# A change to a kernel

A Trainium2 kernel in raw Bass. Each change is traced through the code before it is run; then its result is given, and at the end why.

## The inputs

From the reference program:

~~~python
D_MODEL = 1024
BATCH = 1
SEQ = 256
DEPTH = 1
HEAD_DIM = 64
N_DIFF_HEADS = D_MODEL // 2 // (2 * HEAD_DIM)
DIFF_WIDTH = N_DIFF_HEADS * 2 * HEAD_DIM
N_DIL_HEADS = D_MODEL // 2 // HEAD_DIM
DIL_WIDTH = N_DIL_HEADS * HEAD_DIM
MIX_WIDTH = DIFF_WIDTH + DIL_WIDTH
DIL_PATTERNS = ((128, 1), (512, 4), (2048, 16))
N_BUCKETS = 32
REL_MAX_DIST = 1024
Q_BLOCK = 128
N_EXPERTS = 16
EC_K = 2
D_FF = 256 * ((8 * D_MODEL // 3 + 255) // 256)
NORM_EPS = 1e-6
SUBLN_EPS = 1e-5
NEG = -1e30
DEPTH_2 = 2
GRID_W = 64
CTX_LEN = 256
N_MIXERS = 3
ROPE_THETA = 10000.0
LN_EPS = 1e-5
RMS_EPS = 1e-6
D_FF_2 = 4 * D_MODEL
MLA_HEADS = 8
MLA_Q_RANK = 512
MLA_KV_RANK = 256
MLA_NOPE = 128
MLA_ROPE = 64
MLA_V = 128
NA_HEADS = 16
NA_HEAD_DIM = D_MODEL // NA_HEADS
NA_WIN_ROWS = 8
NA_WIN_COLS = 16
GQA_HEAD_DIM = 128
GQA_Q_HEADS = D_MODEL // GQA_HEAD_DIM
GQA_KV_HEADS = GQA_Q_HEADS // 4
GQA_GROUP = GQA_Q_HEADS // GQA_KV_HEADS
_drawn_inputs = setup_inputs
def setup_inputs(seed=0):
    out = dict(first_inputs(seed))
    for name, value in second_inputs(seed + 1).items():
        if name != "x":
            out[name + "_2"] = value
    return out
def setup_inputs(seed=0):
    import zlib
    import numpy as np
    out = dict(_drawn_inputs(seed))
    spreads = {}
    factors = {'lam_q1': 3.134,
     'lam_q2': 8.0,
     'subln_g': 4.225,
     'norm2_g': 3.586,
     'norm_f_g': 2.85,
     'mla_q_norm_2': 8.0,
     'mla_kv_norm_2': 8.0,
     'na_b_qkv_2': 8.0,
     'na_rpb_2': 8.0}
    for name, (base, spread) in spreads.items():
        noise = np.random.default_rng([zlib.crc32(name.encode()), seed]).standard_normal(out[name].shape)
        drawn = base * np.exp(spread * noise) if base else spread * noise
        out[name] = __import__('jax').numpy.asarray(drawn.astype(out[name].dtype))
    for name, factor in factors.items():
        out[name] = (out[name] * factor).astype(out[name].dtype)
    return out
~~~

## The kernel

This version passes the check below. Parts that the changes do not touch are left out, as marked.

~~~python
from contextlib import ExitStack
import numpy as np
import concourse.bass as bass
from concourse import mybir
F32 = mybir.dt.float32
ALU = mybir.AluOpType
ACT = mybir.ActivationFunctionType
AX = mybir.AxisListType
P = 128
D = 1024
KC = D // P
S = 256
NT = S // P
HD = 64
# ... lines 15 to 19 left out
D_FF = 2816
FCH = D_FF // P
D_FF2 = 4096
MLA_HEADS, Q_RANK, KV_RANK, NOPE, ROPE = 8, 512, 256, 128, 64
# ... lines 24 to 35 left out
C_ID, C_FLIP, C_MASK, C_ROPE, C_IOTA, C_ALL = 0, 128, 256, 512, 768, 800
# ... lines 37 to 62 left out
class Steps:
    def __init__(self, sem, names):
        self.sem, self.names, self.done = sem, list(names), 0
# ... lines 66 to 71 left out
class Count:
    def __init__(self, sem):
        self.sem, self.n = sem, 0
    def take(self, k):
        self.n += k
        return self.n - k
class Job:
    def __init__(self, mms, evac, on, last_of=()):
        self.mms, self.evac, self.on, self.last_of = mms, evac, on, last_of
def build(nc, A):
    ctx = ExitStack()
    with nc.Block(no_gpsimd_drain=True) as block, ctx:
        def sem(name):
            return ctx.enter_context(nc.semaphore(name))
        def sb(name, shape, on=None):
            return (on or ctx).enter_context(nc.sbuf_tensor(name, [P] + list(shape), F32))
        ps = ctx.enter_context(nc.psum_tensor("ps", [P, 8, 512], F32))
        ring = sb("ring", [SLOTS, SLOT])
# ... lines 90 to 93 left out
        small = sb("small", [64])
        zeros = sb("zeros", [P])
        cx = sb("cx", [NT, D])
        kTc = sb("kTc", [KC, S])
        kpeTc = sb("kpeTc", [S])
        vac = sb("vac", [NT, D])
        e_own = sem("moe_own")
        scp = sb("scp", [KC, 32])
        ident = cst[:, C_ID:C_ID + P]
        flip = cst[:, C_FLIP:C_FLIP + P]
        slot_loaded = [sem(f"slot{i}_loaded") for i in range(SLOTS)]
        job_done = Count(sem("job_done"))
        job_act = Count(sem("job_act_evac"))
        job_dve = Count(sem("job_dve_evac"))
        score_done = Count(sem("score_done"))
        max_done = Count(sem("max_done"))
        exp_done = Count(sem("exp_done"))
        probT_done = Count(sem("probT_done"))
        probT_sb = Count(sem("probT_sb"))
        pv_done = Count(sem("pv_done"))
        out_done = Count(sem("out_done"))
        ada_done = Count(sem("ada_done"))
        mlp_used = Count(sem("mlp_piece_used"))
        turned_sums = Count(sem("mlp_turned_sums"))
        weight_sums = Count(sem("mlp_weight_sums"))
        first_done = Count(sem("mlp_first_done"))
# ... lines 120 to 125 stand in the diff
        loads = [0] * SLOTS
        arrival = {}
        fed = [0]
        def plan(src, cols):
            n = len(pieces)
            pieces.append((src, cols))
# ... lines 132 to 134 left out
        class Loop:
            def __init__(self, srcs, turns):
# ... lines 137 to 145 left out
            def arrived(self, pe, m, i):
                pe.wait_ge(slot_loaded[(self.n0 + i) % SLOTS], m * (16 * len(self.srcs) // SLOTS) + arrival[self.n0 + i])
                return self.n0 + i
# ... lines 149 to 189 left out
        def arrived(pe, n):
            pe.wait_ge(slot_loaded[n % SLOTS], arrival[n])
        class Run:
            def __init__(self, jobs, banks=(0, 1, 2, 3)):
# ... lines 194 to 205 left out
            def finished(self, eng):
                for on, s in (("act", job_act), ("dve", job_dve)):
                    if self.count[on]:
                        eng.wait_ge(s.sem, self.first[on] + self.count[on])
# ... lines 210 to 232 left out
        class Pass(Run):
            def __init__(self, jobs, banks, per, used=None):
                super().__init__(jobs, banks)
                self.per, self.used = per, used
# ... lines 237 to 266 left out
            def __init__(self, y, dst, scale, bias, banks=(0, 1, 2, 3)):
                jobs = []
                for c in range(KC):
                    ev, on = turn(c // 2, dst(c), scale(c), bias(c))
                    jobs.append(Job([], ev, on))
                super().__init__(jobs, banks, 2)
                self.y = y
            def pe(self, pe, normed):
                for t in range(NT):
                    normed(pe, t)
                    for c in range(KC):
                        last = nc.tensor.transpose(self.part(c)[:, t * P:t * P + P], self.y[:, t, c * P:(c + 1) * P], ident)
                        if t == NT - 1:
                            last.then_inc(job_done.sem, 1)
# ... lines 281 to 307 left out
        class Attention:
            def __init__(self, name, units, probs, probsT, fill=None, bank=0):
                self.units, self.probs, self.probsT, self.fill = units, probs, probsT, fill
                self.bank = bank
                n = len(units)
                self.b = {k: c.take(n) for k, c in (("s", score_done), ("m", max_done), ("e", exp_done),
                                                    ("t", probT_done), ("ts", probT_sb), ("pv", pv_done),
                                                    ("o", out_done))}
                self.scaled = 0
            def finished(self, eng):
                eng.wait_ge(out_done.sem, self.b["o"] + len(self.units))
            def pe(self, pe):
                for _ in self.pe_units(pe):
                    pass
            def pe_units(self, pe):
                def scores(u):
                    if u >= 2:
                        pe.wait_ge(exp_done.sem, self.b["e"] + u - 1)
                    for lo, hi, lhsT, rhs, start, stop in self.units[u]["scores"]:
                        last = nc.tensor.matmul(ps[:, self.bank + u % 2, lo:hi], lhsT, rhs, start=start, stop=stop,
                                                skip_group_check=True)
                    last.then_inc(score_done.sem, 1)
# ... lines 330 to 364 left out
            def act(self, act):
                for _ in self.act_units(act):
                    pass
# ... lines 368 to 381 left out
            def dve(self, dve, own, tally):
                for _ in self.dve_units(dve, own, tally):
                    pass
            def dve_units(self, dve, own, tally):
# ... lines 386 to 408 left out
                for u, unit in enumerate(self.units):
                    if u + 1 < len(self.units):
                        top(u + 1)
                    nt = unit["nt"]
# ... lines 413 to 417 left out
                    sums = small[:, 8 + 2 * (u % 4):8 + 2 * (u % 4) + nt]
# ... lines 419 to 425 left out
                        nc.vector.tensor_scalar(inv, inv, unit["minus"], None, ALU.mult).then_inc(own, 1)
# ... lines 427 to 432 left out
        class PairAttention:
            PROBS, TURNS = 3, 3
            def __init__(self, name, units, pairs, probs, probsT, evac):
                self.units, self.pairs, self.probs, self.probsT, self.evac = units, pairs, probs, probsT, evac
                self.per = len(units) // len(pairs)
                self.scored, self.top, self.exped, self.inverse, self.scaled, self.turned, self.copied, self.valued, self.out = \
                    (sem(f"{name}_{n}") for n in ("scored", "top", "exp", "inverse", "scaled", "turned", "copied",
                                                  "valued", "out"))
            def finished(self, eng):
                eng.wait_ge(self.out, len(self.pairs))
            def column(self, kind, u, b):
                at = 8 * kind + 2 * (u % 4) + b
                return small[:, at:at + 1]
            def pe(self, pe):
                last_u = len(self.units) - 1
                def scores(u):
                    if u >= 2:
                        pe.wait_ge(self.top, 2 * (u - 1))
                    for b, lo, hi, lhsT, rhs, start, stop in self.units[u]["scores"]:
                        last = nc.tensor.matmul(ps[:, 2 * (u % 2) + b, lo:hi], lhsT, rhs, start=start, stop=stop,
                                                skip_group_check=True)
                    last.then_inc(self.scored, 1)
                def turn_over(u):
                    for b in range(2):
                        i = 2 * u + b
                        pe.wait_ge(self.scaled, i + 1)
                        if i >= self.TURNS:
                            pe.wait_ge(self.copied, i - self.TURNS + 1)
# ... lines 461 to 463 left out
                        last.then_inc(self.turned, 1)
                def times_values(j):
                    pe.wait_ge(self.copied, 2 * self.per * (j + 1))
# ... lines 467 to 471 left out
                    last.then_inc(self.valued, 1)
# ... lines 473 to 481 left out
            def copy(self, act, u, b):
                i = 2 * u + b
                act.wait_ge(self.turned, i + 1)
                j, t = divmod(u, self.per)
                if j >= 2:
                    act.wait_ge(self.valued, j - 1)
# ... lines 488 to 490 left out
            def act(self, act):
                for u in range(len(self.units) + 1):
                    if u < len(self.units):
                        for b in range(2):
                            probs = self.probs[:, u % self.PROBS, b, :]
                            act.wait_ge(self.top, 2 * u + b + 1)
                            if u >= 4:
                                act.wait_ge(self.inverse, 2 * (u - 4) + b + 1)
                            nc.scalar.activation(probs, probs, ACT.Exp, bias=self.column(0, u, b), scale=-1.0,
                                                 accum_out=self.column(1, u, b)).then_inc(self.exped, 1)
                    if u >= 1:
                        for b in range(2):
                            self.copy(act, u - 1, b).then_inc(self.copied, 1)
            def dve(self, dve):
                for u in range(len(self.units) + 1):
                    if u < len(self.units):
                        dve.wait_ge(self.scored, u + 1)
                        for b in range(2):
                            if u >= self.PROBS:
                                dve.wait_ge(self.turned, 2 * (u - self.PROBS) + b + 1)
                            nc.vector.tensor_tensor_reduce(self.probs[:, u % self.PROBS, b, :], ps[:, 2 * (u % 2) + b, :],
                                                           self.units[u]["table"](b), -1.0, 0.0, ALU.add, ALU.min,
                                                           self.column(0, u, b)).then_inc(self.top, 1)
                        for b in range(2):
                            probs = self.probs[:, u % self.PROBS, b, :]
                            dve.wait_ge(self.exped, 2 * u + b + 1)
                            nc.vector.reciprocal(self.column(2, u, b), self.column(1, u, b)).then_inc(self.inverse, 1)
                            dve.wait_ge(self.inverse, 2 * u + b + 1)
                            nc.vector.tensor_scalar(probs, probs, self.column(2, u, b), None, ALU.mult).then_inc(self.scaled, 1)
                    if u >= self.per + 1 and (u - 1) % self.per == 0:
                        self.result(dve, (u - 1) // self.per - 1)
                self.result(dve, len(self.pairs) - 1)
# ... lines 523 to 528 stand in the diff
                self.scored, self.top, self.exped, self.inverse, self.scaled, self.turned, self.copied, self.valued, self.out = \
                    (sem(f"a1_{n}") for n in ("scored", "top", "exp", "inverse", "scaled", "turned", "copied", "valued", "out"))
                self.turns, n = [], 0
                for unit in units:
                    sides = range(1) if unit["lam"] is not None else range(2)
                    self.turns.append([n + b for b in sides])
                    n += len(sides)
            def finished(self, eng):
                eng.wait_ge(self.out, len(self.units))
            def columns(self, kind, u, lo=0, n=4):
                at = 12 * kind + 4 * (u % 3) + lo
                return small[:, at:at + n]
            def pe(self, pe):
                def scores(u):
                    if u >= 1:
                        pe.wait_ge(self.top, 4 * u)
                    q, k = self.units[u]["qk"]
                    for t in range(NT):
                        for b in range(2):
                            rows = slice(HD * b, HD * b + HD)
                            last = nc.tensor.matmul(ps[:, b, t * S:t * S + S], qkT[rows, q, t * P:(t + 1) * P], qkT[rows, k, :],
                                                    start=True, stop=True, skip_group_check=True)
                    last.then_inc(self.scored, 1)
                def turn_over(u):
                    for b, i in enumerate(self.turns[u]):
                        pe.wait_ge(self.scaled, 4 * u + (4 if len(self.turns[u]) == 1 else 2 * b + 2))
                        if i >= 2:
                            pe.wait_ge(self.copied, i - 1)
# ... lines 557 to 561 left out
                        last.then_inc(self.turned, 1)
                def times_values(u):
                    pe.wait_ge(self.copied, self.turns[u][-1] + 1)
                    if u >= 2:
                        pe.wait_ge(self.out, u - 1)
                    for out, lhsT, rhs, start, stop in self.units[u]["values"](ps[:, 4 + u % 2, 0:S], self.probsT[u % 2]):
                        last = nc.tensor.matmul(out, lhsT, rhs, start=start, stop=stop, skip_group_check=True)
                    last.then_inc(self.valued, 1)
# ... lines 570 to 580 left out
            def act(self, act, between):
                n = len(self.units)
                for u in range(n + 1):
                    if u < n:
                        for b in range(2):
                            for t in range(NT):
                                probs = self.probs[u % 3][:, b, t * S:t * S + S]
                                act.wait_ge(self.top, 4 * u + 2 * b + t + 1)
                                if u >= 3:
                                    act.wait_ge(self.inverse, u - 2)
                                nc.scalar.activation(probs, probs, ACT.Exp, bias=self.columns(0, u, 2 * b + t, 1), scale=-1.0,
                                                     accum_out=self.columns(1, u, 2 * b + t, 1)).then_inc(self.exped, 1)
                    if u >= 1:
                        for b, i in enumerate(self.turns[u - 1]):
                            act.wait_ge(self.turned, i + 1)
                            if u >= 3:
                                act.wait_ge(self.valued, u - 2)
# ... lines 598 to 634 left out
            def result(self, dve, u):
                dve.wait_ge(self.valued, u + 1)
                self.units[u]["evac"](ps[:, 4 + u % 2, 0:S]).then_inc(self.out, 1)
        dve_own = sem("dve_own")
        dve_count = [0]
        def link(dve, ins):
            dve_count[0] += 1
            ins.then_inc(dve_own, 1)
            dve.wait_ge(dve_own, dve_count[0])
        def view(tile, a, b):
            return tile[:, :, :].rearrange("p k s -> p (k s)")[:, 0:a * b].rearrange("p (a b) -> p a b", a=a)
# ... lines 646 to 666 left out
        def ln_dve(dve, acts, dves, y, gain, shift, stats, which=""):
# ... lines 668 to 711 left out
        def ln_act(act, acts, dves, which=""):
# ... lines 713 to 750 left out
        def plan_square(w, rows=3):
# ... lines 752 to 778 left out
        hT = sb("hT", [KC, S], first)
# ... lines 780 to 783 left out
        probs = sb("probs", [2, 512], early)
        probsT = sb("probsT", [2, 512], early)
# ... lines 786 to 943 left out
        units = []
        for hh in range(DIFF_HEADS + DIL_HEADS // 2):
# ... lines 946 to 950 left out
            def values(bank, turned, hh=hh, diff=diff):
                if diff:
                    return [(bank[:, t * P:t * P + P], turned[:, 0, c, t * P:t * P + P], vv[:, c, P * hh:P * hh + P], c == 0, c == 1)
                            for t in range(NT) for c in range(2)]
                return [(bank[32 * n:32 * n + 32, :], vv[:, c, P * hh + 32 * n:P * hh + 32 * n + 32], turned[:, n // 2, c, :],
                         c == 0, c == 1) for c in range(2) for n in range(4)]
# ... lines 957 to 980 left out
        def _(pe):
            run_p.finished(pe)
            run_pv.finished(pe)
            att1.pe(pe)
        @block.sync
        def _(sp):
            feed(sp)
        @block.scalar
        def _(act):
            att1.act(act, between)
        @block.vector
        def _(dve):
            dve.wait_ge(win_loaded, 16)
            att1.dve(dve)
# ... lines 995 to 1026 left out
        GROUPS = D_FF2 // (2 * P)
# ... lines 1028 to 1031 left out
        LEAD, PAIRS = 6, GROUPS // 4
# ... lines 1033 to 1059 left out
        pairs = Loop(pair_srcs, PAIRS)
# ... lines 1061 to 1064 left out
        ids_x = {}
        plan_mla(ids_x, "dq", "dkv", "uq", "ukv", "o")
        plan_ada(1, 8, SPLIT)
        LATE = 3
# ... lines 1069 to 1104 left out
        work = sb("work", [S], mid)
# ... lines 1106 to 1174 left out
        def _(sp):
            feed(sp)
# ... lines 1177 to 1265 left out
        def modulated(layer, which, s, dst, off=0):
# ... lines 1267 to 1269 left out
        def gate_jobs(layer, which, s, gB, on=None):
# ... lines 1271 to 1296 left out
        class LatentAttention:
            def __init__(self, s, ids, buf, banks):
                self.s, self.buf = s, buf
                name = f"mla{s}"
                hT, qT, cq, ckv, kpe, cqT, ckvT, qpe, qpeT = (buf[k] for k in
                                                              ("hT", "qT", "cq", "ckv", "kpe", "cqT", "ckvT", "qpe", "qpeT"))
                kT, kpeT, va = (kTc, kpeTc, vac) if s else (buf["kT"], buf["kpeT"], buf["va"])
# ... lines 1304 to 1342 left out
                for hh in range(MLA_HEADS):
                    mms = [((P, 0, S), slot(ids["ukv"][k], 2 * D)[:, 256 * hh:256 * hh + P], ckvT[:, k, :], k == 0, k == 1,
                            False, ids["ukv"][k]) for k in range(2)]
                    ev, on = turn(hh, kT[:, hh, :], None, None, S)
                    jobs.append(Job(mms, ev, on))
                for t in range(NT):
                    for half in range(2):
                        def wv(k, half=half):
                            return slot(ids["ukv"][k], 2 * D).rearrange("p (h f) -> p h f", f=256)[:, 4 * half:4 * half + 4, P:256]
                        mms = [((P, 0, 512), ckvT[:, k, t * P:(t + 1) * P], wv(k), k == 0, k == 1, False, ids["ukv"][k])
                               for k in range(2)]
                        ev, on = turn(half, va[:, t, 512 * half:512 * half + 512])
                        jobs.append(Job(mms, ev, on, ids["ukv"] if (t, half) == (1, 1) else ()))
                self.run_ukv = Run(jobs, banks)
# ... lines 1357 to 1382 stand in the diff
                x1, x2 = (v5[:, :, :, b, :] for b in range(2))
                def tab(n):
                    z = cst[:, C_ROPE + 64 * (2 * table + n):][:, 32 * t:32 * t + 32]
                    return z.rearrange("p (o a f) -> p o a f", o=1, a=2).to_broadcast([P, groups, 2, 16])
                rot = view(self.buf["cqT"], 4, 256)
                def r(i):
                    return rot[:, i, 0:groups * 32].rearrange("p (g a f) -> p g a f", g=groups, a=2)
                for i, (z, n) in enumerate(((x1, 0), (x2, 1), (x1, 1), (x2, 0))):
                    last = nc.vector.tensor_tensor(r(i), z, tab(n), ALU.mult)
                link(dve, last)
                nc.vector.tensor_tensor(x1, r(0), r(1), ALU.subtract)
# ... lines 1394 to 1401 left out
            def act_norm(self, act):
                cq, ckv = self.buf["cq"], self.buf["ckv"]
# ... lines 1404 to 1417 left out
            def dve_norm(self, dve):
                cq, ckv, kpe, v = self.buf["cq"], self.buf["ckv"], self.buf["kpe"], self.v
# ... lines 1420 to 1471 left out
        buf = {"hT": hT, "qT": sb("c_qT", [KC, S], ex), "qpe": sb("c_qpe", [NT, 512], ex), "qpeT": sb("c_qpeT", [4, S], ex)}
# ... lines 1473 to 1480 left out
        lnb = view(pair_buf, 2, D)
# ... lines 1482 to 1485 left out
        lat = LatentAttention(1, ids_c, buf, CB)
# ... lines 1487 to 1525 left out
        e_exp, e_h, e_tr, e_trA, e_trV = (sem(f"moe_{n}") for n in ("exp", "h", "tr", "trA", "trV"))
# ... lines 1527 to 1735 left out
        def _(sp):
            feed(sp)
            pairs.feed(sp)
            feed(sp)
# ... lines 1740 to 1855 left out
        lnb = sb("lnb", [2, D], second)
# ... lines 1857 to 1861 left out
        def _(act):
            act.wait_ge(e_add, N_EXPERTS + 1)
            act.dma_start(lnb[:, 0, :], A["norm_f_g"].partition_broadcast(P)).then_inc(ln_loaded.sem, 16)
            ln_loaded.take(16)
            rms_act(act, af, vf, [x[:, t, :] for t in range(NT)], gB, 0)
        @block.sync
        def _(sp):
            feed(sp)
        @block.vector
        def _(dve):
            link(dve, nc.vector.tensor_tensor(fold[:, 0, :], vcol[:, V_NF:V_NF + 8],
                                              modc[:, 0, 8:16, 0:1].rearrange("p c o -> p (c o)"), ALU.mult))
            rms_dve(dve, af, vf, [(NT, D, 1e-6)], 0)
            for t in range(NT):
                nc.vector.tensor_scalar(x[:, t, :], x[:, t, :], small[:, t:t + 1], None, ALU.mult)\
                  .then_inc(vf.sem, vf(f"x{t}"))
        def mixer_end(name, layer, s, att, o, oT, where, before=None, beside=None, lnb_free=None):
# ... lines 1879 to 1896 left out
            def _(sp):
                feed(sp)
# ... lines 1899 to 1929 left out
            def banks_free(eng):
                run_w.finished(eng)
            def normed(eng, t):
                eng.wait_ge(v.sem, v.at(f"ln_done{t}"))
            return banks_free, normed
        def mlp(name, layer, s, ids, banks_free, input_normed, prefetch=None, beside=None, tail=None, finish=None):
            st = ExitStack()
            hT = sb(f"{name}_hT", [KC, S], st)
# ... lines 1938 to 1944 left out
            run_t = Turned(x, lambda c: hT[:, c, :], lambda c: fold[:, 0, c:c + 1], lambda c: fold[:, 1, c:c + 1])
            a, v = Steps(sem(f"{name}_act"), ["ln_sd0", "ln_sd1"]), Steps(sem(f"{name}_dve"), ["gain"] + ln_names())
            used = mlp_used.take(GROUPS - LATE + 3)
            ln1_loaded = ln_loaded.n
# ... lines 1949 to 1955 stand in the diff
            T = {i + 1: tokens[:, i, :, :] for i in range(4)}
            def weights(g):
                w = slot(ids[1, g], KC * 2 * P).rearrange("p (k f) -> p k f", k=KC)
                rest = ring[:, ids[1, g] % SLOTS, KC * 2 * P:SLOT].rearrange("p (i k f) -> p i k f", i=2, k=4)
                W = {"11": w[:, upper, here], "12": w[:, lower, here], "21": w[:, upper, there], "22": w[:, lower, there]}
                sums = {1: rest[:, 0, :, :], 2: rest[:, 1, :, :], 3: W["21"], 4: fourth[:, :, :]}
                return W, sums
            def value_weights(g):
                w = slot(ids[2, g], 2 * D).rearrange("p (k f) -> p k f", k=2)
                rest = ring[:, ids[2, g] % SLOTS, 2 * D:SLOT].rearrange("p (i f) -> p i f", i=2)
                W = {"11": w[:, 0, 0:512], "12": w[:, 0, 512:1024], "21": w[:, 1, 0:512], "22": w[:, 1, 512:1024]}
                return W, {1: rest[:, 0, :], 2: rest[:, 1, :], 3: W["12"], 4: fourth2[:, g % 2, :]}
            @block.tensor
            def _(pe):
# ... lines 1970 to 1973 left out
                def first(g, turn):
                    W, sums = weights(g)
# ... lines 1976 to 1993 left out
                    if turn:
                        released[ids[1, g]] = (first_done.sem, fb + 2 * g + 2)
                def products(g, turn):
                    A11, A21, A12, A22 = (h1[:, g % 4, fc, t * P:t * P + P] for fc in range(2) for t in range(NT))
                    W, sums = value_weights(g)
                    S1, S2, S3, S4 = (h1_sums[:, g % 2, i, :] for i in range(4))
                    if turn == 0:
                        arrived(pe, ids[2, g])
                        pe.wait_ge(square_done.sem, qb + g + 1)
                        todo = ((4, A11, W["11"]), (5, A12, W["21"]), (7, S3, sums[3]), (6, S2, sums[2]))
                    else:
                        todo = ((1, S1, sums[1]), (2, S4, W["22"]), (3, A22, sums[4]))
# ... lines 2006 to 2011 stand in the diff
                        last.then_inc(mlp_used.sem, 1)
                        released[ids[2, g]] = (mlp_used.sem, used + g + 1)
                def second(g, t, half):
                    if (t, half) == (0, 0):
                        arrived(pe, ids[2, g])
                        pe.wait_ge(square_done.sem, qb + g + 1)
                    if g == SEVEN:
                        pe.wait_ge(folded.sem, ob + 2 * t + half + 1)
                    w2 = slot(ids[2, g], 2 * D).rearrange("p (k f) -> p k f", k=2)
                    for fc in range(2):
                        last = nc.tensor.matmul(ps[:, 4 + 2 * t + half, :], h1[:, g % 4, fc, t * P:(t + 1) * P],
                                                w2[:, fc, 512 * half:512 * half + 512], start=(g == SEVEN and fc == 0),
# ... lines 2024 to 2036 left out
                last.then_inc(mlp_used.sem, 1)
                for half in range(2):
                    for g in range(SEVEN, GROUPS):
                        last = second(g, 1, half)
                    last.then_inc(mlp_used.sem, 1)
                for g in range(SEVEN, GROUPS):
                    released[ids[2, g]] = (mlp_used.sem, used + SEVEN + 3)
                pe.wait_ge(folded.sem, ob + 5)
# ... lines 2045 to 2047 left out
            def _(sp):
                feed(sp)
            @block.scalar
            def _(act):
                load_gate(act, 2 * layer + 1, gB)
                if prefetch:
                    prefetch(act)
                run_t.ev(act, "act")
                act.wait_ge(v.sem, v.at("gain"))
# ... lines 2057 to 2062 stand in the diff
                run_t.finished(dve)
                def minus(out, a, b):
                    return nc.vector.tensor_tensor(out, a, b, ALU.subtract)
                def plus(out, a, b):
                    return nc.vector.tensor_tensor(out, a, b, ALU.add)
                def first_sums(g):
                    arrived(dve, ids[1, g])
                    W, sums = weights(g)
                    plus(sums[1], W["21"], W["22"])
                    minus(sums[3], W["11"], W["21"]).then_inc(weight_sums.sem, 1)
                def second_sum(g):
                    W, sums = weights(g)
                    dve.wait_ge(weight_sums.sem, wsb + 3 * g + 1)
                    minus(sums[2], sums[1], W["11"]).then_inc(weight_sums.sem, 1)
                def last_sum(g):
                    W, sums = weights(g)
                    dve.wait_ge(weight_sums.sem, wsb + 3 * g + 2)
                    minus(sums[4], W["12"], sums[2]).then_inc(weight_sums.sem, 1)
# ... lines 2081 to 2091 left out
                def combine_rest(g):
# ... lines 2093 to 2098 left out
                    if g >= 4:
                        dve.wait_ge(mlp_used.sem, used + g - 3)
# ... lines 2101 to 2103 left out
                def value_operands(g):
                    if g >= 2:
                        dve.wait_ge(mlp_used.sem, used + g - 1)
                    dve.wait_ge(square_done.sem, qb + g + 1)
                    A11, A21, A12, A22 = (h1[:, g % 4, fc, t * P:t * P + P] for fc in range(2) for t in range(NT))
                    S1, S2, S3, S4 = (h1_sums[:, g % 2, i, :] for i in range(4))
# ... lines 2110 to 2122 stand in the diff
                    link(dve, nc.vector.tensor_tensor(y, y, gate, ALU.mult))
                    return nc.vector.scalar_tensor_tensor(part, part, ALPHA, y, ALU.mult, ALU.add)
                def fold_first():
                    dve.wait_ge(mlp_used.sem, used + SEVEN)
                    dve.wait_ge(v.sem, v.at("gain"))
                    dve.wait_ge(gate_loaded.sem, gate_loaded.n)
                    nc.vector.tensor_copy(a_part, ps[:, 4, :]).then_inc(folded.sem, 1)
                    dve.wait_ge(folded.sem, ob + 1)
                    plus(b_part, a_part, ps[:, 5, :]).then_inc(folded.sem, 1)
                    dve.wait_ge(folded.sem, ob + 2)
                    link(dve, update(b_part, 0, 0))
                    plus(a_part, a_part, ps[:, 6, :]).then_inc(folded.sem, 1)
                    dve.wait_ge(folded.sem, ob + 3)
                    plus(b_part, a_part, ps[:, 7, :]).then_inc(folded.sem, 1)
                def fold_rest():
                    dve.wait_ge(folded.sem, ob + 4)
# ... lines 2139 to 2144 left out
                    update(b_part, 1, 0).then_inc(folded.sem, 1)
                minus(T[1], H["12"], H["11"])
                minus(T[3], H["22"], H["12"]).then_inc(turned_sums.sem, 1)
                first_sums(0)
                dve.wait_ge(turned_sums.sem, tsb + 1)
                minus(T[2], H["22"], T[1]).then_inc(turned_sums.sem, 1)
                second_sum(0)
                dve.wait_ge(turned_sums.sem, tsb + 2)
                minus(T[4], H["21"], T[2]).then_inc(turned_sums.sem, 1)
# ... lines 2154 to 2175 left out
                dve.wait_ge(folded.sem, ob + 5)
                for t in range(NT):
                    for half in range(2):
                        dve.wait_ge(mlp_used.sem, used + SEVEN + 1 + (1 + half) * t)
# ... lines 2180 to 2190 left out
                        finish(dve, t)
            st.close()
            def normed(eng, t):
                eng.wait_ge(v.sem, v.at(f"ln_done{t}"))
# ... lines 2195 to 2203 stand in the diff
        @block.tensor
        def _(pe):
            lat.run_t.pe(pe, lambda pe, t: pe.wait_ge(vf.sem, vf.at(f"x{t}")))
            lat.pe_down(pe)
# ... lines 2208 to 2212 left out
            lat.att.pe(pe)
        @block.sync
        def _(sp):
            feed(sp)
            rpb = A["na_rpb_2"]
            src = bass.AP(tensor=rpb.tensor, offset=rpb.offset, ap=[[0, GRID_W], [1, NA_HEADS * RPB_N]])
            sp.dma_start(rpb_rows, src).then_inc(rpb_stored, 16)
        @block.scalar
        def _(act):
            lat.act_down(act)
            lat.act_up(act)
            load_gate(act, 0, gB)
            lat.att.act(act)
        @block.vector
# ... lines 2227 to 2233 stand in the diff
                self.rows_out = sem("ada_rows_out")
            def pe_sum(self, pe):
                for i in range(KC, SPLIT):
                    ada_piece(pe, 1, i, ada1_base, 0, 0, SPLIT - KC - 1)
# ... lines 2238 to 2240 left out
            def dve_rest(self, dve):
                dve.wait_ge(ada_done.sem, ada1_base + 2 * KC)
                dve.wait_ge(self.rows_out, 1)
                for b in range(2):
                    row = self.rows[:, b, :]
                    last = nc.vector.tensor_tensor(row, ps[:, 2 + b, 0:ADA_W], row, ALU.add)
                last.then_inc(self.rows_out, 1)
            def act(self, act):
                act.wait_ge(ada_done.sem, ada1_base + SPLIT)
# ... lines 2250 to 2256 stand in the diff
        naw = sb("na_window", [NA_HEADS, NA_WIN], window_st)
        window_loaded = sem("na_window_loaded")
        def load_window(act):
            act.wait_ge(rpb_stored, 16)
# ... lines 2261 to 2267 left out
        class BiasTables:
            def __init__(self):
                self.cleared, self.ready = sem("na_zeros"), sem("na_tables")
# ... lines 2271 to 2285 left out
        normed = mlp("mlp_x", 0, 0, mlp_x, banks_free, normed, load_window, second_half, tables)
        @block.gpsimd
        def _(pool):
            tables.pool(pool)
        st = ExitStack()
        kT = sb("na_kT", [KC, 2 * S], st)
        va_x = sb("na_v", [NT, D], st)
        va = lambda t: (cx if t < NT else va_x)[:, t % NT, :]
        hT2 = sb("na_hT", [KC, 2 * S], st)
        qT = kTc
# ... lines 2296 to 2325 left out
        def _(pe):
            pe.wait_ge(second_half.rows_out, 2)
            run_tx.pe(pe, normed)
            run_tx.finished(pe)
            run_n.pe(pe)
        @block.sync
        def _(sp):
            feed(sp)
        @block.scalar
        def _(act):
            normed(act, 1)
            act.dma_start(vb[:, :], A["na_b_qkv_2"][0:1, 2 * D:3 * D].partition_broadcast(P)
                          .rearrange("q o d -> q (o d)")).then_inc(na_loaded, 16)
            act.dma_start(kT[:, :, 0:S], kc_dram.rearrange("p (k s) -> p k s", k=KC)).then_inc(kc_loaded, 16)
            run_tx.ev(act, "act")
            run_n.ev(act, "act")
# ... lines 2342 to 2354 left out
        probsT = [flat[:, 2048 * i:2048 * i + 2048].rearrange("p (b c q) -> p b c q", b=2, c=4) for i in range(2)]
        probs = naw[:, :, :].rearrange("p h f -> p (h f)")[:, 0:3072].rearrange("p (u b k) -> p u b k", u=3, b=2)
        oT = qT
        units, pairs_na = [], []
        for j in range(KC):
# ... lines 2360 to 2366 left out
            def values(bank, turned, j=j):
                return [(bank[32 * q:32 * q + 32, :], va(c)[:, P * j + 32 * q:P * j + 32 * q + 32], turned[:, q // 2, c, :],
                         c == 0, c == 3) for c in range(4) for q in range(4)]
            pairs_na.append({"values": values})
        att = PairAttention("na", units, pairs_na, probs, probsT, lambda j, bank: nc.vector.tensor_copy(oT[:, j, :], bank))
        @block.tensor
        def _(pe):
            run_n.finished(pe)
            pe.wait_ge(kc_loaded, 16)
            att.pe(pe)
        @block.sync
        def _(sp):
            run_n.finished(sp)
            store_gate(sp, 2)
            store_gate(sp, 3)
            load_gate(sp, 2, gB)
            feed(sp)
        @block.scalar
        def _(act):
            att.act(act)
        @block.vector
        def _(dve):
            dve.wait_ge(tables.cleared, 1)
            dve.wait_ge(tables.ready, 1)
            att.dve(dve)
        banks_free, normed = mixer_end("na_end", 1, 0, att, None, oT, id_nao, lnb_free=lambda act: act.wait_ge(na_gain, 1))
# ... lines 2393 to 2399 left out
        normed = mlp("mlp_n", 1, 0, mlp_n, banks_free, normed, finish=finish)
        @block.sync
        def _(sp):
            out_dram = A["out"].rearrange("b (t p) d -> p (b t) d", p=P)
            for t in range(NT):
                sp.wait_ge(out_ready, t + 1)
                sp.dma_start(out_dram[:, t, :], x[:, t, :]).then_inc(stored, 16)
            sp.wait_ge(stored, 32)
# ... lines 2408 to 2428 left out
~~~

## The check

Each version is built for the chip and then run in the instruction-level simulator with its race detector on. The run must end, and the outputs must be finite and agree with the reference within bounds. A version can fail by a data race, a semaphore race, a deadlock, NaN or inf, wrong values, a read of memory that it has not written, or a refusal by the build. The simulator fills memory that was never written with NaN and refuses most reads of bytes that still belong to an earlier tile.

## Change 1, to the kernel above

~~~diff
--- before.py
+++ after.py
@@ -120,6 +120,7 @@
         combined = Count(sem("mlp_combined"))
         value_sums = Count(sem("mlp_value_sums"))
         folded = Count(sem("mlp_folded"))
+        piece_sums = Count(sem("mlp_piece_sums"))
         square_done = Count(sem("square_done"))
         pieces = []
         released = {}
@@ -523,6 +524,101 @@
             def result(self, dve, j):
                 dve.wait_ge(self.valued, j + 1)
                 self.evac(j, ps[:, 7, 256 * (j % 2):256 * (j % 2) + S]).then_inc(self.out, 1)
+        class HeadPairs:
+            PROBS, TURNS = 3, 2
+            def __init__(self, name, units, values, out, probs, probsT):
+                self.units, self.values, self.out_tile, self.probs, self.probsT = units, values, out, probs, probsT
+                self.pairs = len(units) // NT
+                self.scored, self.top, self.exped, self.inverse, self.scaled, self.turned, self.copied, self.valued, self.out = \
+                    (sem(f"{name}_{n}") for n in ("scored", "top", "exp", "inverse", "scaled", "turned", "copied",
+                                                  "valued", "out"))
+            def finished(self, eng):
+                eng.wait_ge(self.out, self.pairs)
+            def column(self, kind, u, b):
+                at = 8 * kind + 2 * (u % 4) + b
+                return small[:, at:at + 1]
+            def pe(self, pe):
+                n = len(self.units)
+                def scores(u):
+                    if u >= 2:
+                        pe.wait_ge(self.exped, 2 * (u - 1))
+                    for b, lo, hi, lhsT, rhs, start, stop in self.units[u]:
+                        last = nc.tensor.matmul(ps[:, 2 * (u % 2) + b, lo:hi], lhsT, rhs, start=start, stop=stop,
+                                                skip_group_check=True)
+                    last.then_inc(self.scored, 1)
+                def turn_over(u):
+                    for b in range(2):
+                        i = 2 * u + b
+                        pe.wait_ge(self.scaled, i + 1)
+                        if i >= self.TURNS:
+                            pe.wait_ge(self.copied, i - self.TURNS + 1)
+                        for c in range(4):
+                            last = nc.tensor.transpose(ps[:, 4 + i % self.TURNS, c * P:c * P + P],
+                                                       self.probs[:, u % self.PROBS, b, c * P:c * P + P], ident)
+                        last.then_inc(self.turned, 1)
+                def times_values(j):
+                    pe.wait_ge(self.copied, 2 * NT * (j + 1))
+                    if j >= 2:
+                        pe.wait_ge(self.out, j - 1)
+                    for b in range(2):
+                        for c in range(4):
+                            last = nc.tensor.matmul(ps[:, 6 + j % 2, S * b:S * b + S], self.values(2 * j + b, c),
+                                                    self.probsT[j % 2][:, b, c, :], start=(c == 0), stop=(c == 3),
+                                                    skip_group_check=True)
+                    last.then_inc(self.valued, 1)
+                scores(0)
+                scores(1)
+                for u in range(n):
+                    turn_over(u)
+                    if u >= NT and u % NT == 0:
+                        times_values(u // NT - 1)
+                    if u + 2 < n:
+                        scores(u + 2)
+                times_values(self.pairs - 1)
+            def act(self, act):
+                for u in range(len(self.units) + 1):
+                    if u < len(self.units):
+                        for b in range(2):
+                            act.wait_ge(self.top, 2 * u + b + 1)
+                            if u >= self.PROBS:
+                                act.wait_ge(self.turned, 2 * (u - self.PROBS) + b + 1)
+                            if u >= 4:
+                                act.wait_ge(self.inverse, 2 * (u - 4) + b + 1)
+                            nc.scalar.activation(self.probs[:, u % self.PROBS, b, :], ps[:, 2 * (u % 2) + b, :], ACT.Exp,
+                                                 bias=self.column(0, u, b), accum_out=self.column(1, u, b))\
+                              .then_inc(self.exped, 1)
+                    if u >= 1:
+                        j, t = divmod(u - 1, NT)
+                        for b in range(2):
+                            i = 2 * (u - 1) + b
+                            act.wait_ge(self.turned, i + 1)
+                            if j >= 2:
+                                act.wait_ge(self.valued, j - 1)
+                            nc.scalar.activation(self.probsT[j % 2][:, b, :, t * P:t * P + P],
+                                                 ps[:, 4 + i % self.TURNS, :].rearrange("p (c q) -> p c q", c=4),
+                                                 ACT.Identity).then_inc(self.copied, 1)
+            def dve(self, dve):
+                n = len(self.units)
+                def tops(u):
+                    dve.wait_ge(self.scored, u + 1)
+                    for b in range(2):
+                        nc.vector.reduce_max(self.column(0, u, b), ps[:, 2 * (u % 2) + b, :], AX.X, negate=True)\
+                          .then_inc(self.top, 1)
+                def result(j):
+                    dve.wait_ge(self.valued, j + 1)
+                    nc.vector.tensor_copy(self.out_tile(j), ps[:, 6 + j % 2, :].rearrange("p (b q) -> p b q", b=2))\
+                      .then_inc(self.out, 1)
+                for u in range(n):
+                    tops(u)
+                    for b in range(2):
+                        probs = self.probs[:, u % self.PROBS, b, :]
+                        dve.wait_ge(self.exped, 2 * u + b + 1)
+                        nc.vector.reciprocal(self.column(2, u, b), self.column(1, u, b)).then_inc(self.inverse, 1)
+                        dve.wait_ge(self.inverse, 2 * u + b + 1)
+                        nc.vector.tensor_scalar(probs, probs, self.column(2, u, b), None, ALU.mult).then_inc(self.scaled, 1)
+                    if u >= NT + 1 and (u - 1) % NT == 0:
+                        result((u - 1) // NT - 1)
+                result(self.pairs - 1)
         class FirstAttention:
             def __init__(self, units, probs, probsT, fill):
                 self.units, self.probs, self.probsT, self.fill = units, probs, probsT, fill
@@ -1357,26 +1453,39 @@
                 self.run_q = Run(transposes(4, lambda t, c: qpe[:, t, c * P:(c + 1) * P], lambda c: qpeT[:, c, :]), banks)
                 self.a = Steps(sem(f"{name}_act"), rms_names(4))
                 self.v = Steps(sem(f"{name}_dve"), ["var", "norms"] + ["rope_q"] * (s == 0))
+                if s == 0:
+                    units = []
+                    for j in range(MLA_HEADS // 2):
+                        for t in range(NT):
+                            sc = []
+                            for b in range(2):
+                                for n, keys in enumerate((kTc, kT)):
+                                    sc.append((b, n * S, n * S + S, qT[:, 2 * j + b, t * P:(t + 1) * P], keys[:, 2 * j + b, :],
+                                               n == 0, False))
+                            for n, rot in enumerate((kpeTc, kpeT)):
+                                for b in range(2):
+                                    rows = slice(HD * b, HD * b + HD)
+                                    sc.append((b, n * S, n * S + S, qpeT[rows, j, t * P:(t + 1) * P], rot[rows, :], False, True))
+                            units.append(sc)
+                    def values_x(hh, c):
+                        return (vac if c < NT else va)[:, c % NT, P * hh:P * hh + P]
+                    turned = [view(tile, 2, 4 * S).rearrange("p b (c q) -> p b c q", c=4) for tile in (hT, lnb)]
+                    self.att = HeadPairs(name, units, values_x, lambda j: qT[:, 2 * j:2 * j + 2, :],
+                                         buf["work"][:, :].rearrange("p (u b k) -> p u b k", u=3, b=2), turned)
+                    return
                 self.o = view(hT, NT, D)
                 units = []
-                nq = 1 if s == 0 else NT
                 for hh in range(MLA_HEADS):
                     lo = HD * (hh % 2)
-                    for t0 in range(0, NT, nq):
-                        sc = []
-                        for t in range(nq):
-                            tt = t0 + t
-                            sets = [(kT, kpeT)] if s else [(kTc, kpeTc), (kT, kpeT)]
-                            for n, (keys, rot) in enumerate(sets):
-                                at = (n + t) * S
-                                sc.append((at, at + S, qT[:, hh, tt * P:(tt + 1) * P], keys[:, hh, :], True, False))
-                                sc.append((at, at + S, qpeT[lo:lo + HD, hh // 2, tt * P:(tt + 1) * P],
-                                           rot[lo:lo + HD, :], False, True))
-                        def values(c, hh=hh):
-                            tile = vac if s or c < NT else va
-                            return tile[:, c % NT, P * hh:P * hh + P]
-                        units.append({"nt": nq, "scores": sc, "v": values,
-                                      "out": lambda t, hh=hh, t0=t0: self.o[:, t0 + t, P * hh:P * hh + P]})
+                    sc = []
+                    for t in range(NT):
+                        at = t * S
+                        sc.append((at, at + S, qT[:, hh, t * P:(t + 1) * P], kT[:, hh, :], True, False))
+                        sc.append((at, at + S, qpeT[lo:lo + HD, hh // 2, t * P:(t + 1) * P], kpeT[lo:lo + HD, :], False, True))
+                    def values(c, hh=hh):
+                        return vac[:, c % NT, P * hh:P * hh + P]
+                    units.append({"nt": NT, "scores": sc, "v": values,
+                                  "out": lambda t, hh=hh: self.o[:, t, P * hh:P * hh + P]})
                 self.att = Attention(name, units, cq, view(cqT, 2, 512), bank=banks[0])
             def rope(self, dve, y, groups, table, t):
                 v5 = y.rearrange("p (g a b f) -> p g a b f", g=groups, a=2, b=2)
@@ -1949,7 +2058,7 @@
             SEVEN = GROUPS - LATE
             tsb, wsb, fb, cb, qb = (turned_sums.take(3), weight_sums.take(3 * GROUPS), first_done.take(2 * GROUPS),
                                     combined.take(2 * GROUPS), square_done.take(GROUPS))
-            vsb, ob = value_sums.take(SEVEN), folded.take(5)
+            vsb, ob, psb = value_sums.take(SEVEN), folded.take(5), piece_sums.take(4 * SEVEN)
             upper, lower = slice(0, 4), slice(4, 8)
             here, there = slice(0, P), slice(P, 2 * P)
             H = {"11": hT[:, upper, here], "12": hT[:, upper, there], "21": hT[:, lower, here], "22": hT[:, lower, there]}
@@ -2006,6 +2115,7 @@
                     for n, (bank, lhsT, rhs) in enumerate(todo):
                         if turn == 0 and n == 2:
                             pe.wait_ge(value_sums.sem, vsb + g + 1)
+                            pe.wait_ge(piece_sums.sem, psb + 4 * g + 4)
                         last = nc.tensor.matmul(ps[:, bank, :], lhsT, rhs, start=(g == 0), stop=(g == SEVEN - 1),
                                                 skip_group_check=True)
                     if turn:
@@ -2057,6 +2167,20 @@
                 load_ln(act, 2, layer, lnb)
                 ln_root(act, a, v, 0)
                 ln_root(act, a, v, 1)
+            @block.gpsimd
+            def _(pool):
+                banks_free(pool)
+                for g in range(SEVEN):
+                    arrived(pool, ids[2, g])
+                    W, sums = value_weights(g)
+                    nc.gpsimd.tensor_tensor(sums[1], W["12"], W["11"], ALU.subtract).then_inc(piece_sums.sem, 1)
+                    pool.wait_ge(piece_sums.sem, psb + 4 * g + 1)
+                    nc.gpsimd.tensor_tensor(sums[2], W["22"], sums[1], ALU.subtract).then_inc(piece_sums.sem, 1)
+                    nc.gpsimd.tensor_tensor(sums[3], W["22"], W["12"], ALU.subtract).then_inc(piece_sums.sem, 1)
+                    pool.wait_ge(piece_sums.sem, psb + 4 * g + 3)
+                    if g >= 2:
+                        pool.wait_ge(mlp_used.sem, used + g - 1)
+                    nc.gpsimd.tensor_tensor(sums[4], W["21"], sums[2], ALU.subtract).then_inc(piece_sums.sem, 1)
             @block.vector
             def _(dve):
                 run_t.ev(dve, "dve")
@@ -2110,13 +2234,7 @@
                     plus(S1, A21, A22)
                     link(dve, minus(S3, A11, A21))
                     link(dve, minus(S2, S1, A11))
-                    minus(S4, A12, S2)
-                    arrived(dve, ids[2, g])
-                    W, sums = value_weights(g)
-                    minus(sums[1], W["12"], W["11"])
-                    link(dve, minus(sums[3], W["22"], W["12"]))
-                    link(dve, minus(sums[2], W["22"], sums[1]))
-                    minus(sums[4], W["21"], sums[2]).then_inc(value_sums.sem, 1)
+                    minus(S4, A12, S2).then_inc(value_sums.sem, 1)
                 a_part, b_part = fourth2[:, 0, :], fourth2[:, 1, :]
                 def update(y, t, half):
                     part, gate = x[:, t, 512 * half:512 * half + 512], gB[:, 512 * half:512 * half + 512]
@@ -2195,9 +2313,10 @@
             return normed
         st = ExitStack()
         buf = {k: sb(f"x_{k}", shape, st) for k, shape in
-               {"hT": [KC, S], "qT": [MLA_HEADS, S], "cq": [NT, Q_RANK], "ckv": [NT, KV_RANK + ROPE], "kpe": [NT, 2 * ROPE],
-                "cqT": [4, S], "ckvT": [2, S], "qpe": [NT, 512], "qpeT": [4, S], "kT": [KC, S], "kpeT": [S],
-                "va": [NT, D]}.items()}
+               {"hT": [KC, S], "qT": [MLA_HEADS, S], "work": [3 * D], "ckv": [NT, KV_RANK + ROPE], "kpe": [NT, 2 * ROPE],
+                "ckvT": [2, S], "qpeT": [4, S], "kT": [KC, S], "kpeT": [S], "va": [NT, D]}.items()}
+        for i, (k, n) in enumerate((("cq", NT), ("cqT", 4), ("qpe", NT))):
+            buf[k] = buf["work"][:, D * i:D * (i + 1)].rearrange("p (a b) -> p a b", a=n)
         lat = LatentAttention(0, ids_x, buf, (0, 1, 2, 3))
         rpb_rows = nc.dram_tensor("rpb_rows", [GRID_W, NA_HEADS * RPB_N], F32).ap()
         rpb_stored = sem("rpb_rows_stored")
@@ -2227,7 +2346,7 @@
         def _(dve):
             lat.dve_down(dve)
             lat.dve_up(dve)
-            lat.att.dve(dve, dve_own, dve_count)
+            lat.att.dve(dve)
         class SecondHalf:
             def __init__(self):
                 self.rows = ada_rows
@@ -2250,7 +2369,7 @@
                 row_out(self.rows[:, 0, :], 0, "act")
                 row_out(self.rows[:, 1, :], 1, "act").then_inc(self.rows_out, 1)
         second_half = SecondHalf()
-        banks_free, normed = mixer_end("mla0_end", 0, 0, lat.att, lat.o, buf["qT"], ids_x["o"],
+        banks_free, normed = mixer_end("mla0_end", 0, 0, lat.att, None, buf["qT"], ids_x["o"],
                                        None, second_half)
         st.close()
         window_st = ExitStack()
~~~

### Trace

1. Hunks in order.
 - `piece_sums` is a new semaphore count.
 - `HeadPairs` is new: nine semaphores, PSUM banks 0-3 (scores), 4-5 (turns), 6-7 (values), `small` columns 0-23, three probs slots, two probsT tiles.
 - `LatentAttention` with s == 0 builds `HeadPairs`: probs in `buf["work"]`, probsT in `hT` and `lnb`, output into `qT`. The s == 1 branch is simplified.
 - `psb` takes 4*13 counts.
 - `products` gains a wait. A GPSIMD block makes the four weight sums, and `value_operands` loses them.
 - `work` replaces cq, cqT and qpe. `att.dve` loses two arguments, and `mixer_end` gets `None` for `o`.

2. Score accumulation. For b=0, `kTc` writes columns 0:256 with start, then `kT` writes 256:512 without. The Trainium skill's PSUM page says a first matmul clears the bits of the whole bank, so the second finds clear bits and overwrites. The rope matmuls then add. Bank b always receives row half b, so two row tiles never meet in one bank: b=0 uses rows 0-63 into bank 0 or 2, b=1 uses rows 64-127 into bank 1 or 3. In values, b=1's start clears bits after b=0's sum is complete, and the data stay. Sound.

3. Does the loop hang? n=8.
 - PE issues scores(0) and scores(1). At u=0, turn_over(0) needs scaled 1 and 2, then scores(2) needs exped 2.
 - DVE at u=0 runs tops(0), waits for exped 1 and 2, and scales. ACT at u=1 does exp(1), then copy(0).
 - At u=2 PE's turn_over(2) needs copied 3 and 4, i.e. copy(1). ACT issues that after exp(2), which needs top(2), from scores(2) issued at u=0.
 - times_values(0) needs copied 4. DVE's result(0) comes at u=3 and needs valued 1, already issued at PE u=2.
 - Last trips: times_values(2) at u=6 needs out 1; result(2) at DVE u=7 needs valued 3; after the loops times_values(3) needs copied 16 and out 2, and ACT's iteration 8 supplies copy(7). No cycle.

4. Is each reuse guarded?
 - Score bank for u=2: exped 2, covering both halves of unit 0; each exp waited for its top.
 - Turn bank 4+i%2: copied i-1, which is the copy of i-2.
 - probs[u%3]: turned 2*(u-3)+b+1.
 - probsT[j%2]: valued j-1, the read by pair j-2.
 - Value bank: out j-1.
 - Column kind 1: inverse from u-4. Kind 0: DVE waited for exped of u-4 earlier in its own program.
 - The reciprocal is followed by `dve.wait_ge(self.inverse, 2 * u + b + 1)` before its result is a scalar operand. All close.

5. `qT` overwritten while needed? result(j) writes heads 2j and 2j+1 after valued j+1. The scores of units 2j and 2j+1 precede times_values(j) on PE, whose matmuls complete in program order by the TensorE page. Later scores use later heads. The output is [value dims, queries] per head, the layout of `oT`, and `mixer_end` already takes `None` for `o` in the na call. `values_x` matches: columns 0:256 are context keys with c=0,1 in `vac`.

6. `work` is 3072 floats: cq 0:1024, cqT 1024:2048, qpe 2048:3072, disjoint, and 3*2*512 = 3072 for probs. Space is unchanged. The unit-0 exp comes after scores(0), which reads `qpeT`, evacuated from transposes of `qpe`; cq and cqT are consumed earlier in that chain. The rope scratch in cqT precedes those transposes too. The PE waits at 2208-2212 are left out.

7. `lnb` as probsT[1]. It is [2, D] = 2048 floats, and `view(tile, 2, 4 * S)` needs 2048. ACT writes it from pair 1 on, and PE reads it in times_values(1) and (3). Two questions arise: is `norm_f_g` in `lnb[:, 0, :]` consumed before, and does `mixer_end` reload `lnb` only after times_values(3)? The reader of the gain is in no printed line, and ACT's lines in `mixer_end` (1899-1929) are left out. ACT's last copy does not wait for valued 4, so an immediate reload there would race. No `lnb_free` is passed for mla0_end. A reload after the projection's evacuation would be ordered through `att.finished`. The printed lines decide neither; the risk stays open.

8. GPSIMD sums for g=0. sums[1]=W12-W11 goes to the slot's tail, then a wait for psb+1. sums[2] reads sums[1], and sums[3] overwrites W12, whose only other reader, sums[1], is complete. The wait for psb+3 can be met only by all three increments. sums[4] reads sums[2] and writes `fourth2[:, 0, :]`. The GPSIMD page demands a wait only where another core's partitions are read; elementwise work stays on native partitions, and waits stand anyway. The operands are fp32 SBUF, so no PSUM rule applies.

9. PE side. Turn 0 reads W11 and W21 first, which nothing overwrites; at n=2 it waits `value_sums` g+1 and `piece_sums` psb+4g+4. Turn 1 follows with sums[1], W22 and sums[4]. S1, S3 and S2 precede S4 on DVE, with links, so S4's increment covers them. g=2: the pool waits `mlp_used` used+1, products(0); g=12 waits used+11, products(10). These match the wait DVE keeps for its own operands. No cycle. Release comes after mlp_used, after PE has consumed all four sums, so no GPSIMD write trails the refill.

10. Does GPSIMD start too early on `fourth2`? DVE formerly wrote it in its own program order. Now `banks_free(pool)` supplies `run_w.finished`, which covers attention buffers read before the projection. Whether a `mixer_end` scratch shares those bytes is in omitted lines. In the second mlp, the earlier fold's use of `fourth2` is behind DVE work that precedes the later projection. `fold_first` waits `used + SEVEN`, after every GPSIMD write.

11. Does `tables.pool` now wait behind this loop harmfully? It follows on the same queue; the printed attention DVE block waits for `cleared` and `ready` only after the mlp. `tables` is passed as tail, whose body is omitted; the pool loop itself depends only on PE progress through group 10.

12. Weighing. Every printed handshake of `HeadPairs` and the GPSIMD sums counts out. The riskiest new access is `lnb` as probsT[1]; within the attention `act.wait_ge(self.valued, j - 1)` orders it, while its reload lies in unseen lines. If that ordering were missing, a race would be met first. On the printed evidence the expected result is a pass, with moderate doubt.

Verdict before the run: it passes the check (chance of passing: 62 in 100).

### Result

The version passed the check.

## Why change 1 passed

A near version failed with a data race:

~~~text
RaceCondition: Single-core race (core 0)
WRITE(ring) without proper synchronization with prior op READ(ring) which is DVE instruction #1053, but this WRITE is only synchronized with DVE instructions through #1019.
Prior Instruction I-9901 : DVE TENSOR_TENSOR_REDUCE_ADD_MIN wait:S[na_turned]>=1 out=[dt.float32@na_window_set:[[3504, 128], [1, 512]], dt.float32@small_set+6:[[64, 128], [1, 1]]] in=[dt.float32@ps_set+1024:[[4096, 128], [1, 512]], dt.float32@ring_set+5120:[[24576, 128], [1, 512]], 0, -1] isa_opcode=174 verify=True op_name=TENSOR_TENSOR_REDUCE_ADD_MIN rd1_en=True subdim=0 shape=CustomDveShape.TTSS imm2=0.0 row=2 perf_max=0 stateful=False 
[cut]
~~~

From that version to this one:

~~~diff
--- before.py
+++ after.py
@@ -2170,4 +2170,5 @@
             @block.gpsimd
             def _(pool):
+                banks_free(pool)
                 for g in range(SEVEN):
                     arrived(pool, ids[2, g])
~~~

The riskiest new access is Pool's first write into a ring slot's tail. `value_weights` takes `rest = ring[:, ids[2, g] % SLOTS, 2 * D:SLOT]`, and `sums[1]` lies there. `arrived(pool, ids[2, g])` vouches for the loaded weights in the slot's front part, but not for every earlier reader of the tail.

The near version lacked `banks_free(pool)`, and the message names that hazard: a ring write synchronized with DVE only through #1019, while #1053 still reads ring. The printed reader is I-9901. `wait:S[na_turned]>=1`, `small_set+6` and `ps_set+1024` fit `PairAttention.dve` at u=3, b=0, and `ring_set+5120` is its `table(b)` operand. With SLOT = 3072 (2048 plus two pieces of 512), 5120 is 3072 + 2048, the tail of slot 1. The writer is cut off; likely it is Pool's `sums[1]` in `mlp_n`.

Here `banks_free` runs `run_w.finished(eng)`. Each table read leads through `top`, `exped`, `scaled`, `turned`, `copied` and `valued` to `out`, and the projection should follow that (its waits are left out). Formerly DVE made these sums itself, behind its own table reads in its queue. The rule, that conflicting accesses on two engines need a wait, comes from the message and the Trainium skill's overview: the engines are unsynchronized.

On a chip. No chip run of this version is shown, and a pass in the simulator leaves that open.

The trace in hindsight. The pass was reached without the decisive hazard. Step 10 found the right line, `banks_free(pool)`, but tied it to `fourth2`; step 8 checked the order among the Pool sums and never asked who last read the ring tail they write. The message shows a DVE table read there.

Step 11 is false in "the pool loop itself depends only on PE progress through group 10": the loop also waits on `banks_free(pool)` and on `arrived(pool, ids[2, g])` for every g from 0 to 12. Step 2's "Bank b always receives row half b" holds only for the rope matmuls: the matmuls with `keys[:, 2 * j + b, :]` use all 128 rows. The rest of the counts agree: GROUPS 16, SEVEN 13, and g=12 waits for used+11.

Steps 6, 7, 10 and 11 rested partly on left-out lines. The run settles, in the simulator, the doubts on the `lnb` reload and on scratch sharing `fourth2`.

To carry over. When sums written into shared buffer space move to another engine, list who last read those very bytes, here the ring tail as well as the loaded part, and find the new engine's wait that covers that reader; a wait for the load's arrival need not.
